# A change to a kernel

A Trainium2 kernel in Tile for eight cores. Each change is traced through the code before it is run; then its result is given, and at the end why.

## The inputs

From the reference program:

~~~python
D_MODEL = 2048
BATCH = 1
SEQ = 256
DEPTH = 1
N_MIXERS = 2
N_A = (DEPTH + N_MIXERS - 1) // N_MIXERS
N_B = DEPTH // N_MIXERS
HEAD_DIM = 64
N_MAPS = D_MODEL // HEAD_DIM
DA_HEADS = N_MAPS // 2
DA_VDIM = 2 * HEAD_DIM
SW_Q_HEADS = N_MAPS
SW_KV_HEADS = 4
SW_WINDOW = 128
BLOCK = 128
NUM_BUCKETS = 32
MAX_DISTANCE = 128
D_FF = 5632
CONV_WIDTH = 3
EPS = 1e-6
kernel_name = "hybrid_diffattn_swa_sink_convffn"
_drawn_inputs = setup_float32
def setup_float32(seed: int = 0) -> dict:
    key = jax.random.key(0)
    ks = jax.random.split(key, 23)
    def nrm(k, shape, scale):
        return jax.random.normal(k, shape, jnp.float32) * scale
    da_w = 2 * DA_HEADS * 2 * HEAD_DIM + DA_HEADS * DA_VDIM
    sw_w = (SW_Q_HEADS + 2 * SW_KV_HEADS) * HEAD_DIM
    return {
        "x": nrm(ks[0], (BATCH, SEQ, D_MODEL), 1.0),
        "rel_table": nrm(ks[1], (NUM_BUCKETS, N_MAPS), 0.5),
        "attn_norm_g": 1.0 + nrm(ks[2], (DEPTH, D_MODEL), 0.02),
        "ffn_norm_g": 1.0 + nrm(ks[3], (DEPTH, D_MODEL), 0.02),
        "da_w_qkv": nrm(ks[4], (N_A, D_MODEL, da_w), D_MODEL ** -0.5),
        "da_w_o": nrm(ks[5], (N_A, DA_HEADS * DA_VDIM, D_MODEL), (DA_HEADS * DA_VDIM) ** -0.5),
        "da_q_gain": 1.0 + nrm(ks[6], (N_A, HEAD_DIM), 0.02),
        "da_k_gain": 1.0 + nrm(ks[7], (N_A, HEAD_DIM), 0.02),
        "da_lam_q1": nrm(ks[8], (N_A, HEAD_DIM), 0.1),
        "da_lam_k1": nrm(ks[9], (N_A, HEAD_DIM), 0.1),
        "da_lam_q2": nrm(ks[10], (N_A, HEAD_DIM), 0.1),
        "da_lam_k2": nrm(ks[11], (N_A, HEAD_DIM), 0.1),
        "da_sub_gain": 1.0 + nrm(ks[12], (N_A, DA_VDIM), 0.02),
        "sw_w_qkv": nrm(ks[13], (N_B, D_MODEL, sw_w), D_MODEL ** -0.5),
        "sw_w_o": nrm(ks[14], (N_B, SW_Q_HEADS * HEAD_DIM, D_MODEL), (SW_Q_HEADS * HEAD_DIM) ** -0.5),
        "sw_q_gain": 1.0 + nrm(ks[15], (N_B, HEAD_DIM), 0.02),
        "sw_k_gain": 1.0 + nrm(ks[16], (N_B, HEAD_DIM), 0.02),
        "sw_sinks": nrm(ks[17], (N_B, SW_Q_HEADS), 1.0),
        "ffn_w_in": nrm(ks[18], (DEPTH, D_MODEL, 2 * D_FF), D_MODEL ** -0.5),
        "ffn_conv_w": nrm(ks[19], (DEPTH, CONV_WIDTH, 2 * D_FF), CONV_WIDTH ** -0.5),
        "ffn_conv_b": nrm(ks[20], (DEPTH, 2 * D_FF), 0.02),
        "ffn_w_out": nrm(ks[21], (DEPTH, D_FF, D_MODEL), D_FF ** -0.5),
    }
def setup_float32(seed=0):
    import zlib
    import numpy as np
    out = dict(_drawn_inputs(seed))
    spreads = {}
    factors = {'ffn_norm_g': 4.816,
     'da_q_gain': 3.904,
     'da_k_gain': 4.201,
     'da_lam_k1': 8.0,
     'da_lam_q2': 8.0,
     'da_sub_gain': 4.448,
     'ffn_conv_b': 4.697}
    for name, (base, spread) in spreads.items():
        noise = np.random.default_rng([zlib.crc32(name.encode()), seed]).standard_normal(out[name].shape)
        drawn = base * np.exp(spread * noise) if base else spread * noise
        out[name] = __import__('jax').numpy.asarray(drawn.astype(out[name].dtype))
    for name, factor in factors.items():
        out[name] = (out[name] * factor).astype(out[name].dtype)
    return out
def setup_inputs():
    return {k: jnp.asarray(v).astype(jnp.bfloat16) for k, v in setup_float32(0).items()}
~~~

## The kernel

This version passes the check below.

~~~python
import numpy as np
import ml_dtypes
import concourse.bass as bass
import concourse.tile as tile
from concourse import mybir
BF = mybir.dt.bfloat16
F32 = mybir.dt.float32
F16 = mybir.dt.float16
ACTF = mybir.ActivationFunctionType
ALU = mybir.AluOpType
AX = mybir.AxisListType
EPS = 1e-6
LAM_INIT = 0.2
GROUPS = [list(range(8))]
OUTSTANDING = 5
def input_shard_spec():
    ax = ("core_a", "core_b", "hbm")
    return {
        "rel_table": (None, ax),
        "ffn_norm_g": (None, ax),
        "da_w_o": (None, None, ax),
        "ffn_w_out": (None, None, ax),
    }
def _onehot_rev():
    d = 255 - np.arange(256)
    df = np.maximum(d, 1).astype(np.float32)
    large = 16 + (np.log(df / np.float32(16)) / np.float32(np.log(8.0)) * np.float32(16)).astype(np.int32)
    b = np.where(d < 16, d, np.minimum(large, 31))
    oh = np.zeros((32, 256), np.float32)
    oh[b, np.arange(256)] = 1.0
    return oh.astype(ml_dtypes.bfloat16)
def kernel(tc, ins, outs):
    nc = tc.nc
    out = outs[0]
    x = ins["x"]
    wqkv = ins["da_w_qkv"]
    w_in = ins["ffn_w_in"]
    act = nc.scalar.activation
    mm = nc.tensor.matmul
    SYNC = mybir.DependencyInfo(mybir.DependencyClass.Sync, mybir.DependencyReason.DATA)
    from contextlib import ExitStack
    with ExitStack() as es:
        sb = es.enter_context(tc.sbuf_pool(name="sb", bufs=1))
        wk2 = es.enter_context(tc.sbuf_pool(name="wk2", bufs=2))
        wp = es.enter_context(tc.sbuf_pool(name="wp", bufs=3))
        psz = es.enter_context(tc.psum_pool(name="psz", bufs=1))
        ps = es.enter_context(tc.psum_pool(name="ps", bufs=7))
        def bank(shape, dtype, name):
            return ps.tile(shape, dtype, name=name, tag="m")
        o_0 = [sb.tile([128, 8, 128], BF, name=f"o_0{h}") for h in range(2)]
        h_0 = [sb.tile([128, 8, 128], BF, name=f"h_0{cb}") for cb in range(2)]
        o_1 = sb.tile([128, 8, 2, 128], BF, name="o_1")
        h_1 = sb.tile([128, 8, 2, 128], BF, name="h_1")
        ssq_all = [sb.tile([8, 128], F32, name=f"ssq_all{t}") for t in range(2)]
        a_all = [[sb.tile([128, 8, 128], BF, name=f"a_all{j}_{t}") for t in range(2)] for j in range(5)]
        a_half = [sb.tile([128, 4, 128], BF, name=f"a_half_{t}") for t in range(2)]
        FIN = ((0, 0, 256), (1, 0, 192), (1, 192, 256))
        fin = [sb.tile([128, 8, 256], BF, name=f"fin{t}") for t in range(2)]
        landing = [fin[t][:, :, c0:c1] for t, c0, c1 in FIN]
        shared = [*o_0, o_1, *h_0, h_1, *ssq_all, *[b for a in a_all for b in a], *a_half]
        cc = es.enter_context(
            tc.collective(replica_groups=GROUPS, sems=len(shared) + len(FIN), shared_outs=[t[:] for t in shared] + [t[:] for t in fin])
        )
        sem_of = {id(t): s for t, s in zip(shared, cc.sems)}
        def gather_ap(s, dst, src, pattern="R p f -> S p R f", **kw):
            inc = cc.remote_dma_broadcast_einops(dst, src, remote_sem=s, repeat=pattern, **kw)
            cc.wait_inc(s, inc, acquire=[dst])
        def gather(dst, src, *args, **kw):
            gather_ap(sem_of[id(dst)], dst[:], src, *args, **kw)
        def gather2(dst, src):
            gather(dst, src, "R p b f -> S p R b f")
        es.enter_context(tc.manual_schedule(engines={mybir.EngineType.PE, mybir.EngineType.SP, mybir.EngineType.Activation, mybir.EngineType.DVE}))
        ones = sb.tile([128, 256], BF, name="ones")
        nc.vector.memset(ones[:], 1.0)
        ident = sb.tile([128, 128], BF, name="ident")
        nc.gpsimd.memset(ident[:], 0.0)
        nc.gpsimd.affine_select(out=ident[:], in_=ident[:], compare_op=ALU.not_equal, fill=1.0, base=0, pattern=[[-1, 128]], channel_multiplier=1)
        anti = sb.tile([128, 128], BF, name="anti")
        nc.gpsimd.memset(anti[:], 0.0)
        nc.gpsimd.affine_select(out=anti[:], in_=anti[:], compare_op=ALU.not_equal, fill=1.0, base=-127, pattern=[[1, 128]], channel_multiplier=1)
        rows1 = sb.tile([32, 128], BF, name="rows1")
        nc.vector.memset(rows1[:], 0.0)
        zt = psz.tile([128, 512], F32, name="zt", tag="z")
        def warm(n, cols=256):
            for _ in range(n):
                mm(zt[:, 0:cols], lhsT=ones[:, 0:128], rhs=ones[:, 0:cols], start=True, stop=True)
        nc.scalar.dma_start(out=rows1[0:16, :], in_=ins["attn_norm_g"][0, :].rearrange("(k p) -> k p", p=128))
        rel_sb = sb.tile([32, 4], BF, name="rel_sb")
        nc.scalar.dma_start(out=rel_sb[:], in_=ins["rel_table"][:, :])
        oh_d = nc.inline_tensor(_onehot_rev(), name="onehot_rev")
        oh = sb.tile([32, 256], BF, name="oh")
        nc.scalar.dma_start(out=oh[:], in_=oh_d[:, :])
        nc.scalar.preload_act_table_set("natural_log_exp_and_others")
        stream = []
        gate = []
        def load(dst, src):
            d = nc.sync.dma_start(out=dst, in_=src)
            if len(stream) >= OUTSTANDING:
                tc.add_manual_dep(d.ins, stream[-OUTSTANDING].ins.name, SYNC, reason="pace the weight stream")
            for g in gate:
                tc.add_manual_dep(d.ins, g.ins.name, SYNC, reason="leave the DMA engines to the exchange")
            stream.append(d)
        x_sb = [sb.tile([128, 2048], BF, name=f"x{t}") for t in range(2)]
        wq_sb, wk_sb, wv_sb = [wp.tile([128, 16, 256], BF, name=n, tag="w") for n in ("wq", "wk", "wv")]
        def load_x(t, hf):
            load(x_sb[t][:, hf * 1024:(hf + 1) * 1024], x[0, t * 128:(t + 1) * 128, hf * 1024:(hf + 1) * 1024])
        load_x(0, 0)
        load_x(0, 1)
        pid = nc.sync.partition_id()
        def load_w(w_sb, base, cs=range(4)):
            for c in cs:
                load(
                    w_sb[:, c * 4:(c + 1) * 4, :],
                    wqkv[0, c * 512:(c + 1) * 512, bass.ds(pid * 256 + base, 256)].rearrange("(k p) n -> p k n", p=128),
                )
        gr_d = nc.dram_tensor("gr_scratch", [4, 384], BF)
        gr_sb = sb.tile([4, 384], BF, name="gr_sb")
        btoe = sb.tile([128, 4, 256], BF, name="btoe")
        xs = sb.tile([128, 2, 256], BF, name="xs")
        wo_sb = sb.tile([128, 16, 256], BF, name="wo")
        wo_v = ins["da_w_o"][0].rearrange("(k p) n -> p k n", p=128)
        winA = sb.tile([128, 16, 512], BF, name="winA")
        winB = sb.tile([128, 16, 896], BF, name="winB")
        winH = sb.tile([128, 16, 128], BF, name="winH")
        w_in_v = w_in[0].rearrange("(k p) n -> p k n", p=128)
        wout_t = [wp.tile([128, 16, 256], BF, name=f"wout{j}", tag="w") for j in range(3)]
        wout_sb = [wout_t[j // 2][:, (j % 2) * 8:(j % 2) * 8 + 8, :] for j in range(5)]
        wouth_sb = wout_t[2][:, 8:12, :]
        w_out_v = ins["ffn_w_out"][0].rearrange("(r c) n -> c r n", c=704)
        def weights():
            for c in range(4):
                yield wo_sb[:, c * 4:(c + 1) * 4, :], wo_v[:, c * 4:(c + 1) * 4, :]
            for w_sb, off, n, width in ((winA, 0, 4, 256), (winB, 256, 2, 448)):
                for k in range(0, 16, n):
                    for g in range(2):
                        yield w_sb[:, k:k + n, g * width:(g + 1) * width], w_in_v[:, k:k + n, bass.ds(pid * 704 + g * 5632 + off, width)]
            for j in range(5):
                for q in range(2):
                    yield wout_sb[j][:, q * 4:(q + 1) * 4], w_out_v[j * 128:(j + 1) * 128, q * 4:(q + 1) * 4]
                    if j < 4:
                        r = j * 2 + q
                        yield wouth_sb[r * 16:(r + 1) * 16], ins["ffn_w_out"][0, r * 704 + 640:(r + 1) * 704].rearrange("(a p) n -> p a n", a=4)
        rest = weights()
        def load_next(n):
            for _, (dst, src) in zip(range(n), rest):
                load(dst, src)
        load_w(wq_sb, 0)
        rows1b = sb.tile([32, 128], BF, name="rows1b")
        nc.gpsimd.memset(rows1b[:], 0.0)
        for k, nm in ((0, "da_q_gain"), (1, "da_k_gain")):
            nc.gpsimd.dma_start(out=rows1b[k:k + 1, :].rearrange("o (t d) -> o t d", t=2), in_=ins[nm][0:1, :].unsqueeze(1).broadcast_to([1, 2, 64]))
        nc.gpsimd.dma_start(out=rows1b[2:3, :], in_=ins["da_sub_gain"][0:1, :])
        nc.gpsimd.dma_start(out=rows1b[3:5, :], in_=ins["ffn_norm_g"][0, :].rearrange("(k p) -> k p", p=128))
        lam_in = sb.tile([1, 4, 64], BF, name="lam_in")
        for k, nm in enumerate(("da_lam_q1", "da_lam_k1", "da_lam_q2", "da_lam_k2")):
            nc.gpsimd.dma_start(out=lam_in[:, k, :], in_=ins[nm][0:1, :])
        gpid = nc.gpsimd.partition_id()
        rows2 = sb.tile([64, 128], BF, name="rows2")
        nc.vector.memset(rows2[:], 0.0)
        cw, cb_ = ins["ffn_conv_w"], ins["ffn_conv_b"]
        for g in range(2):
            for tap in range(3):
                nc.gpsimd.dma_start(out=rows2[g * 20 + tap * 5: g * 20 + tap * 5 + 5, :], in_=cw[0, tap, bass.ds(gpid * 704 + g * 5632, 640)].rearrange("(j c) -> j c", c=128))
            nc.gpsimd.dma_start(out=rows2[g * 20 + 15:g * 20 + 20, :], in_=cb_[0, bass.ds(gpid * 704 + g * 5632, 640)].rearrange("(j c) -> j c", c=128))
            nc.gpsimd.dma_start(out=rows2[40:43, g * 64:(g + 1) * 64], in_=cw[0, :, bass.ds(gpid * 704 + g * 5632 + 640, 64)])
            nc.gpsimd.dma_start(out=rows2[43:44, g * 64:(g + 1) * 64], in_=cb_[0:1, bass.ds(gpid * 704 + g * 5632 + 640, 64)])
        bones = sb.tile([128, 128], BF, name="bones")
        nc.vector.memset(bones[:], 0.0)
        nc.vector.memset(bones[0:64, 0:64], 1.0 / 64)
        nc.vector.memset(bones[64:128, 64:128], 1.0 / 64)
        ones_f = sb.tile([8, 128], F32, name="ones_f")
        nc.vector.memset(ones_f[:], 1.0)
        eps_t = sb.tile([128, 2], F32, name="eps_t")
        nc.vector.memset(eps_t[:, 0:1], EPS)
        nc.vector.memset(eps_t[:, 1:2], EPS * EPS)
        nc.vector.memset(gr_sb[:], -1e30)
        ones_1 = sb.tile([1, 128], F32, name="ones_1")
        nc.vector.memset(ones_1[:], 1.0)
        conv_in = [sb.tile([128, 258], BF, name=f"conv_in{i}") for i in range(11)]
        for t_ in conv_in:
            nc.vector.memset(t_[:, 0:2], 0.0)
        cols1 = sb.tile([128, 32], F32, name="cols1")
        xT = [sb.tile([128, 16, 128], BF, name=f"xT{t}") for t in range(2)]
        scr = sb.tile([128, 1024], BF, name="scr")
        ssq4 = sb.tile([128, 2, 2], F32, name="ssq4")
        msx = sb.tile([128, 2], F32, name="msx")
        rx = sb.tile([128, 2], F32, name="rx")
        emx = sb.tile([128, 2, 128], BF, name="emx")
        def x_tr(t, c):
            pt = bank([128, 4, 128], BF, "pt")
            for k in range(4):
                nc.tensor.transpose(pt[:, k, :], x_sb[t][:, (c * 4 + k) * 128:(c * 4 + k + 1) * 128], ident[:])
            return pt
        def x_ev(t, c, pt, on_act):
            if on_act:
                for k in range(4):
                    act(xT[t][:, c * 4 + k, :], pt[:, k, :], ACTF.Copy, scale=cols1[:, c * 4 + k:c * 4 + k + 1])
            else:
                nc.vector.tensor_tensor(xT[t][:, c * 4:(c + 1) * 4, :], pt[:], cols1[:, c * 4:(c + 1) * 4].unsqueeze(2).broadcast_to([128, 4, 128]), ALU.mult)
        def x_squares(t, hfs=(0, 1)):
            for hf in hfs:
                act(scr[:], x_sb[t][:, hf * 1024:(hf + 1) * 1024], ACTF.Square, accum_out=ssq4[:, hf, t:t + 1])
        def x_stats(t):
            c = slice(t, t + 1)
            nc.vector.tensor_scalar(msx[:, c], ssq4[:, 0, c], ssq4[:, 1, c], 1.0 / 2048, ALU.add, ALU.mult)
            nc.vector.tensor_scalar(emx[:, t, :], ones[:, 0:128], msx[:, c], EPS, ALU.mult, ALU.mult)
        def x_rstd(t):
            c = slice(t, t + 1)
            act(rx[:, c], msx[:, c], ACTF.Ln, bias=eps_t[:, 0:1])
            act(rx[:, c], rx[:, c], ACTF.Exp, scale=-0.5)
        def proj(dst, w_sb, t, kts):
            for kt in kts:
                for h in range(2):
                    mm(dst[:, h, :], lhsT=w_sb[:, kt, h * 128:(h + 1) * 128], rhs=xT[t][:, kt, :], start=kt == 0 and h == 0, stop=kt == 15 and h == 1)
        pvv = [None, None]
        def proj_v(t, kts):
            for kt in kts:
                mm(pvv[t][:], lhsT=xT[t][:, kt, :], rhs=wv_sb[:, kt, :], start=kt == 0, stop=kt == 15)
        v_sb = [sb.tile([128, 256], BF, name=f"v_sb{t}") for t in range(2)]
        def v_copy(t):
            nc.vector.tensor_scalar(v_sb[t][:], pvv[t][:], rx[:, t:t + 1], None, ALU.mult)
        class Norm:
            def __init__(self, acc, t, gain, nm):
                self.acc, self.t, self.gain, self.nm = acc, t, gain, nm + str(t)
            def square(self):
                self.sq = sb.tile([128, 2, 128], BF, name="sq" + self.nm)
                act(self.sq[:], self.acc[:], ACTF.Square)
            def var(self):
                self.pv = bank([128, 2, 128], F32, "pv" + self.nm)
                mm(self.pv[:], lhsT=bones[:], rhs=self.sq[:], start=True, stop=False)
                for h in range(2):
                    mm(self.pv[:, h, :], lhsT=emx[:, self.t, :], rhs=ident[:], start=False, stop=h == 1)
            def rstd(self):
                self.rs = sb.tile([128, 2, 128], F32, name="rs" + self.nm)
                act(self.rs[:], self.pv[:], ACTF.Ln, bias=eps_t[:, 1:2])
                act(self.rs[:], self.rs[:], ACTF.Exp, scale=-0.5)
            def scale(self):
                n_ = sb.tile([128, 2, 128], F16, name="n" + self.nm)
                nc.vector.scalar_tensor_tensor(n_[:], self.acc[:], gains[:, self.gain:self.gain + 1], self.rs[:], ALU.mult, ALU.mult)
                return n_
        qn, kn = [None, None], [None, None]
        sc = [None, None]
        def score_bias(b):
            sc[b] = [bank([128, 2, 128 * (b + 1)], F32, f"s{b}_{m}") for m in range(2)]
            for m in range(2):
                for h in range(2):
                    mm(sc[b][m][:, h, :], lhsT=anti[:], rhs=btoe[:, 2 * h + m, 128 * (1 - b):256], start=h == 0, stop=False)
        def scores(b):
            for h in range(2):
                for kb in range(b + 1):
                    for m in range(2):
                        r = slice(m * 64, m * 64 + 64)
                        mm(sc[b][m][:, h, kb * 128:(kb + 1) * 128], lhsT=qn[b][r, h, :], rhs=kn[kb][r, h, :], start=False, stop=h == 1 and kb == b)
        zsum = [sb.tile([128, 4], F32, name=f"zsum{b}") for b in range(2)]
        nmax = [sb.tile([128, 4], F32, name=f"nmax{b}") for b in range(2)]
        zr = [sb.tile([128, 4], F32, name=f"zr{b}") for b in range(2)]
        pe = [sb.tile([128, 4, 128 * (b + 1)], BF, name=f"pe{b}") for b in range(2)]
        dg = [sb.tile([128, 4, 128], BF, name=f"dg{b}") for b in range(2)]
        def row_max(b):
            for m in range(2):
                nc.vector.tensor_reduce(nmax[b][:, 2 * m:2 * m + 2], sc[b][m][:], axis=AX.X, op=ALU.max, negate=True)
        def exps(b):
            for m in range(2):
                for h in range(2):
                    c = m * 2 + h
                    act(pe[b][:, c, :], sc[b][m][:, h, :], ACTF.Exp, bias=nmax[b][:, c:c + 1], accum_out=zsum[b][:, c:c + 1])
        def diags(b):
            nc.vector.reciprocal(zr[b][:], zsum[b][:])
            for h in range(2):
                act(dg[b][:, h, :], ident[:], ACTF.Copy, scale=zr[b][:, h:h + 1])
                nc.vector.tensor_scalar(dg[b][:, 2 + h, :], ident[:], zr[b][:, 2 + h:3 + h], nlam[:], ALU.mult, ALU.mult)
        po = [None, None]
        aT = [sb.tile([128, 2, b + 1, 128], BF, name=f"aT{b}") for b in range(2)]
        oT = [sb.tile([128, 2, 128], BF, name=f"oT{b}") for b in range(2)]
        ors = [sb.tile([128, 2, 128], F32, name=f"ors{b}") for b in range(2)]
        osq = [sb.tile([128, 2, 128], BF, name=f"osq{b}") for b in range(2)]
        def combine(b):
            pas = [bank([128, 2 - b, b + 1, 128], F32, f"pa{b}") for _ in range(b + 1)]
            for h in range(2):
                for kb in range(b + 1):
                    for m in range(2):
                        mm(pas[h * b][:, h * (1 - b), kb, :], lhsT=pe[b][:, 2 * m + h, kb * 128:(kb + 1) * 128], rhs=dg[b][:, 2 * m + h, :], start=m == 0, stop=m == 1)
            if b == 0:
                nc.vector.tensor_copy(aT[0][:], pas[0][:])
            else:
                for h in range(2):
                    nc.vector.tensor_copy(aT[1][:, h:h + 1], pas[h][:])
        def attend(b):
            po[b] = bank([128, 2, 128], F32, f"po{b}")
            for h in range(2):
                for kb in range(b + 1):
                    mm(po[b][:, h, :], lhsT=v_sb[kb][:, h * 128:(h + 1) * 128], rhs=aT[b][:, h, kb, :], start=kb == 0, stop=kb == b)
            for h in range(2):
                if b == 0:
                    act(osq[b][:, h, :], po[b][:, h, :], ACTF.Square)
            if b == 1:
                act(osq[b][:], po[b][:], ACTF.Square)
        def sub_norm(b):
            for hs in ((0,), (1,)) if b == 0 else ((0, 1),):
                sl = slice(hs[0], hs[-1] + 1)
                pov = bank([128, len(hs), 128], F32, f"pov{b}{hs[0]}")
                mm(pov[:], lhsT=ones[:, 0:128], rhs=osq[b][:, sl, :], start=True, stop=True)
                act(ors[b][:, sl, :], pov[:], ACTF.Ln, bias=eps_t[:, 0:1], scale=1.0 / 128)
                act(ors[b][:, sl, :], ors[b][:, sl, :], ACTF.Exp, scale=-0.5)
                g = nc.vector.scalar_tensor_tensor(oT[b][:, sl, :], po[b][:, sl, :], gains[:, 2:3], ors[b][:, sl, :], ALU.mult, ALU.mult)
                if b == 0:
                    gather(o_0[hs[0]], oT[b][:, hs[0], :])
                else:
                    gather2(o_1, oT[b][:])
            gate.append(g)
        hT = [sb.tile([128, 2, 128], BF, name=f"hT{t}") for t in range(2)]
        hsq = [sb.tile([128, 2, 128], BF, name=f"hsq{t}") for t in range(2)]
        gains = sb.tile([128, 8], F32, name="gains")
        def o_rhs(t, kt):
            return o_0[kt % 2][:, kt // 2, :] if t == 0 else o_1[:, kt // 2, kt % 2, :]
        def h_rhs(t, kt):
            return h_0[kt % 2][:, kt // 2, :] if t == 0 else h_1[:, kt // 2, kt % 2, :]
        def out_proj(t):
            ph = [bank([128, 128], F32, f"ph{t}{cb}") for cb in range(2)]
            for cb in range(2):
                mm(ph[cb][:], lhsT=xs[:, t, cb * 128:(cb + 1) * 128], rhs=ident[:], start=True, stop=False)
            for i in range(2):
                for cb in range(2):
                    for r in range(8):
                        kt = 2 * r + i
                        mm(ph[cb][:], lhsT=wo_sb[:, kt, cb * 128:(cb + 1) * 128], rhs=o_rhs(t, kt), start=False, stop=i == 1 and r == 7)
            hg = sb.tile([128, 2, 128], BF, name=f"hg{t}")
            for cb in range(2):
                g_ = nc.vector.tensor_scalar(hg[:, cb, :], ph[cb][:], gains[:, 3 + cb:4 + cb], None, ALU.mult)
                if t == 0:
                    gather(h_0[cb], hg[:, cb, :])
            if t == 1:
                gather2(h_1, hg[:])
            gate.append(g_)
            for cb in range(2):
                act(hsq[t][:, cb, :], ph[cb][:], ACTF.Square)
            for cb in range(2):
                act(hT[t][:, cb, :], ph[cb][:], ACTF.Copy)
        def row_sums(t):
            pss = bank([1, 128], F32, f"pss{t}")
            for cb in range(2):
                mm(pss[:], lhsT=ones[:, 0:1], rhs=hsq[t][:, cb, :], start=cb == 0, stop=cb == 1)
            ssq = sb.tile([1, 128], F32, name=f"ssq{t}")
            nc.vector.tensor_copy(ssq[:], pss[:])
            gather(ssq_all[t], ssq[:], "R p f -> S (R p) f")
        warm(8)
        pts = [x_tr(0, c) for c in range(2)]
        p1 = bank([128, 32], BF, "p1")
        nc.tensor.transpose(p1[:], rows1[:], ident[0:32, 0:32])
        nc.vector.tensor_copy(cols1[:], p1[:])
        x_ev(0, 0, pts[0], False)
        x_ev(0, 1, pts[1], True)
        pr = bank([4, 256], F32, "pr")
        mm(pr[:], lhsT=rel_sb[:], rhs=oh[:], start=True, stop=True)
        nc.vector.tensor_copy(gr_sb[:, 0:256], pr[:])
        load_w(wk_sb, 2048, range(1))
        nc.sync.dma_start(out=gr_d[:, :], in_=gr_sb[:])
        load_w(wk_sb, 2048, range(1, 4))
        base_ap = gr_d[:, :]
        nc.sync.dma_start(out=btoe[:], in_=bass.AP(base_ap.tensor, 0, [[1, 128], [384, 4], [1, 256]]))
        load_x(1, 0)
        load_x(1, 1)
        load_w(wv_sb, 4096)
        load(xs[:], x[0, :, bass.ds(pid * 256, 256)].rearrange("(t p) n -> p t n", p=128))
        load_next(6)
        for c in range(2, 4):
            x_ev(0, c, x_tr(0, c), False)
        x_squares(0)
        x_stats(0)
        pq = bank([128, 2, 128], F32, "pq0")
        proj(pq, wq_sb, 0, range(16))
        lsum = sb.tile([1, 2], F32, name="lsum")
        lprod = sb.tile([1, 2, 64], F32, name="lprod")
        for k in range(2):
            nc.vector.tensor_tensor(lprod[:, k, :], lam_in[:, 2 * k, :], lam_in[:, 2 * k + 1, :], ALU.mult)
        nc.vector.reduce_sum(lsum[:], lprod[:], axis=AX.X)
        act(lsum[:], lsum[:], ACTF.Exp)
        nlam1 = sb.tile([1, 1], F32, name="nlam1")
        nc.vector.tensor_tensor(nlam1[:], lsum[:, 1:2], lsum[:, 0:1], ALU.subtract)
        nc.vector.tensor_scalar(nlam1[:], nlam1[:], -LAM_INIT, None, ALU.add)
        p1b = bank([128, 32], BF, "p1b")
        nc.tensor.transpose(p1b[:], rows1b[:], ident[0:32, 0:32])
        nc.vector.tensor_copy(gains[:, 0:5], p1b[:, 0:5])
        nc.vector.tensor_scalar(gains[:, 0:1], gains[:, 0:1], 0.125, None, ALU.mult)
        nc.vector.tensor_scalar(gains[:, 2:3], gains[:, 2:3], 1.0 - LAM_INIT, None, ALU.mult)
        q0 = Norm(pq, 0, 0, "q")
        q0.square()
        pk = bank([128, 2, 128], F32, "pk0")
        proj(pk, wk_sb, 0, range(16))
        k0 = Norm(pk, 0, 1, "k")
        k0.square()
        plam = bank([128, 1], F32, "plam")
        mm(plam[:], lhsT=ones_1[:], rhs=nlam1[:], start=True, stop=True)
        nlam = sb.tile([128, 1], F32, name="nlam")
        nc.vector.tensor_copy(nlam[:], plam[:])
        q0.var()
        q0.rstd()
        k0.var()
        k0.rstd()
        qn[0] = q0.scale()
        pts = [x_tr(1, 0)]
        score_bias(0)
        warm(3)
        x_ev(1, 0, pts[0], False)
        kn[0] = k0.scale()
        x_squares(1, (0,))
        pts.append(x_tr(1, 1))
        scores(0)
        row_max(0)
        exps(0)
        x_ev(1, 1, pts[1], False)
        pts = [x_tr(1, c) for c in (2, 3)]
        x_ev(1, 2, pts[0], False)
        pq = bank([128, 2, 128], F32, "pq1")
        pvv[0] = bank([128, 256], F32, "pvv0")
        x_rstd(0)
        proj_v(0, range(0, 8))
        proj(pq, wq_sb, 1, range(0, 8))
        proj_v(0, range(8, 16))
        diags(0)
        x_squares(1, (1,))
        combine(0)
        v_copy(0)
        x_ev(1, 3, pts[1], False)
        x_stats(1)
        proj(pq, wq_sb, 1, range(8, 12))
        attend(0)
        proj(pq, wq_sb, 1, range(12, 16))
        q1 = Norm(pq, 1, 0, "q")
        pk = bank([128, 2, 128], F32, "pk1")
        sub_norm(0)
        load_next(3)
        q1.square()
        proj(pk, wk_sb, 1, range(0, 16))
        q1.var()
        q1.rstd()
        qn[1] = q1.scale()
        x_rstd(1)
        k1 = Norm(pk, 1, 1, "k")
        k1.square()
        pvv[1] = bank([128, 256], F32, "pvv1")
        proj_v(1, range(0, 6))
        k1.var()
        k1.rstd()
        kn[1] = k1.scale()
        proj_v(1, range(6, 8))
        out_proj(0)
        load_next(13)
        proj_v(1, range(8, 16))
        score_bias(1)
        scores(1)
        v_copy(1)
        row_max(1)
        row_sums(0)
        exps(1)
        p2 = bank([128, 64], BF, "p2")
        nc.tensor.transpose(p2[:], rows2[:], ident[0:64, 0:64])
        cols2 = sb.tile([128, 64], F32, name="cols2")
        nc.vector.tensor_copy(cols2[:], p2[:])
        diags(1)
        rB = sb.tile([128, 256], F32, name="rB")
        def row_stats(t):
            prs = bank([128, 128], F32, f"prs{t}")
            mm(prs[:], lhsT=ones_f[:], rhs=ssq_all[t][:], start=True, stop=True)
            act(rB[:, t * 128:(t + 1) * 128], prs[:], ACTF.Ln, bias=eps_t[:, 0:1], scale=1.0 / 2048)
            act(rB[:, t * 128:(t + 1) * 128], rB[:, t * 128:(t + 1) * 128], ACTF.Exp, scale=-0.5)
        def up(regions, t, kts, after=()):
            for kt in kts:
                if kt in after:
                    after[kt]()
                for dst, w_sb, col, first, last in regions:
                    mm(dst, lhsT=w_sb[:, kt, col:col + 128], rhs=h_rhs(t, kt), start=first and kt == 0, stop=last and kt == 15)
        COLS = [(winA, 0), (winA, 256), (winA, 128), (winA, 384), (winB, 0), (winB, 448), (winB, 128), (winB, 576), (winB, 256), (winB, 704), (winH, 0)]
        def regions(pu, blocks):
            return [(pu[:, i, :], *COLS[b], i == 0, i == len(blocks) - 1) for i, b in enumerate(blocks)]
        def tap(blk, k):
            if blk == 10:
                return cols2[:, 40 + k:41 + k]
            c = blk % 2 * 20 + k * 5 + blk // 2
            return cols2[:, c:c + 1]
        class Block:
            def __init__(self, j, t, pus):
                self.j, self.t, self.pus = j, t, pus
                self.blks = (10,) if j == 5 else (2 * j, 2 * j + 1)
                self.c = [sb.tile([128, 128], BF, name=f"c{j}_{t}_{i}") for i in range(len(pus))]
                self.lo = 2 + t * 128
            def s1(self):
                lo, t = self.lo, self.t
                for pu, blk, c1 in zip(self.pus, self.blks, self.c):
                    tt = conv_in[blk]
                    nc.vector.tensor_tensor(tt[:, lo:lo + 128], pu, rB[:, t * 128:(t + 1) * 128], ALU.mult)
                    act(c1[:], tt[:, lo:lo + 128], ACTF.Identity, scale=tap(blk, 2), bias=tap(blk, 3))
                return self
            def s2(self):
                for c1, blk in zip(self.c, self.blks):
                    for k in (1, 0):
                        nc.vector.scalar_tensor_tensor(c1[:], conv_in[blk][:, self.lo - 2 + k:self.lo + 126 + k], tap(blk, k), c1[:], ALU.mult, ALU.add)
                return self
            def silu(self):
                n = 64 if self.j == 5 else 128
                if self.j == 5:
                    self.up = wk2.tile([64, 128], BF, name="uph")
                    act(self.up[:], self.c[0][64:128, :], ACTF.Copy)
                else:
                    self.up = self.c[1]
                self.sg = wk2.tile([n, 128], BF, name="sg")
                act(self.sg[:], self.c[0][0:n, :], ACTF.Silu)
                return self
            def s3(self):
                j, t = self.j, self.t
                aj = sb.tile([64 if j == 5 else 128, 128], BF, name=f"aj{j}_{t}")
                nc.vector.tensor_tensor(aj[:], self.sg[:], self.up[:], ALU.mult)
                if j == 5:
                    gather(a_half[t], aj[:], "R (a p) f -> S (R p) a f", sizes={"a": 4})
                else:
                    gather(a_all[j][t], aj[:])
        def fin_1():
            sub_norm(1)
        pu = bank([128, 4, 128], F32, "puA0")
        up(regions(pu, (0, 1, 2, 3)), 0, (0, 2, 4, 6, 1, 3, 5, *range(7, 16)), {13: lambda: combine(1)})
        t0 = [Block(j, 0, (pu[:, 2 * j, :], pu[:, 2 * j + 1, :])) for j in range(2)]
        pu = bank([128, 4, 128], F32, "puB0")
        r0 = regions(pu, (4, 5, 6, 7))
        up(r0, 0, range(0, 6), {1: lambda: attend(1), 3: fin_1, 5: lambda: row_stats(0)})
        load_next(100)
        for b in t0:
            b.s1().s2()
        out_proj(1)
        for g in range(2):
            act(winH[:, :, g * 64:(g + 1) * 64], winB[:, :, g * 448 + 384:g * 448 + 448], ACTF.Copy)
        up(r0, 0, range(6, 16), {9: lambda: row_sums(1)})
        t0 += [Block(j, 0, (pu[:, 2 * j - 4, :], pu[:, 2 * j - 3, :])) for j in (2, 3)]
        pu = bank([128, 2, 128], F32, "puB1")
        up(regions(pu, (8, 9)), 0, range(16))
        t0.append(Block(4, 0, (pu[:, 0, :], pu[:, 1, :])))
        for b in t0[2:4]:
            b.s1().s2()
        row_stats(1)
        nc.scalar.preload_act_table(ACTF.Silu)
        t0[4].s1().s2()
        for b in t0[:4]:
            b.silu().s3()
        pu = bank([128, 1, 128], F32, "puB2")
        up(regions(pu, (10,)), 0, range(16))
        t0.append(Block(5, 0, (pu[:, 0, :],)))
        prev = t0[4].silu()
        todo = [t0[5]]
        for j in range(6):
            blks = (10,) if j == 5 else (2 * j, 2 * j + 1)
            pu = bank([128, len(blks), 128], F32, f"pu{j}")
            up(regions(pu, blks), 1, range(16))
            todo.append(Block(j, 1, [pu[:, i, :] for i in range(len(blks))]))
        for b in todo:
            b.s1()
            prev.s3()
            prev = b.s2().silu()
        prev.s3()
        for i, (t, c0, c1) in enumerate(FIN):
            pout = bank([128, c1 - c0], F32, f"pout{i}")
            for cb in range(2):
                lo, hi = max(c0, cb * 128), min(c1, cb * 128 + 128)
                if lo < hi:
                    mm(pout[:, lo - c0:hi - c0], lhsT=hT[t][:, cb, :], rhs=ident[:, lo - cb * 128:hi - cb * 128], start=lo == c0, stop=False)
            for j in range(5):
                for r in range(8):
                    mm(pout[:], lhsT=a_all[j][t][:, r, :], rhs=wout_sb[j][:, r, c0:c1], start=False, stop=False)
            for a in range(4):
                mm(pout[:], lhsT=a_half[t][:, a, :], rhs=wouth_sb[:, a, c0:c1], start=False, stop=a == 3)
            ob = sb.tile([128, c1 - c0], BF, name=f"ob{i}")
            nc.vector.tensor_copy(ob[:], pout[:])
            gather_ap(cc.sems[len(shared) + i], landing[i], ob[:])
            if i != 1:
                nc.sync.dma_start(out=out[0, t * 128:(t + 1) * 128, :].rearrange("p (r n) -> p r n", r=8), in_=fin[t][:])
~~~

## The check

Each version is built for the chip and then run in the instruction-level simulator with its race detector on. The run must end, and the outputs must be finite and agree with the reference within bounds. A version can fail by a data race, a semaphore race, a deadlock, NaN or inf, wrong values, a read of memory that it has not written, or a refusal by the build. The simulator fills memory that was never written with NaN and refuses most reads of bytes that still belong to an earlier tile. Tile gives a tile its slot at its first write; tiles of one tag take their slots in the order in which the code first writes them, while other ready work may be reordered; a deadlock over slots is found when the kernel is built. The race detector takes semaphore waits and drains, with what follows from them, as order. Queue order serves between TensorE's matmuls and transposes, except in the row-tile case below; on another engine it does not order a compute instruction's write after an earlier compute instruction's read, whatever the distance. It also counts as data races, when nothing orders them, two engines on one PSUM bank and 32-partition quadrant, reads included; two matmuls from different row tiles of one tiling mode into one bank and quadrant; and two Pool instructions in which different Q7 cores both read or both write the same 16 partitions, the cores being counted from each operand's start partition. A wait on an engine's compute instruction covers its earlier compute instructions. Most reads of SBUF or PSUM bytes last written under another tensor's name are refused, padding included.

## Change 1, to the kernel above

~~~diff
--- before.py
+++ after.py
@@ -47,17 +47,15 @@
         ps = es.enter_context(tc.psum_pool(name="ps", bufs=7))
         def bank(shape, dtype, name):
             return ps.tile(shape, dtype, name=name, tag="m")
-        o_0 = [sb.tile([128, 8, 128], BF, name=f"o_0{h}") for h in range(2)]
-        h_0 = [sb.tile([128, 8, 128], BF, name=f"h_0{cb}") for cb in range(2)]
-        o_1 = sb.tile([128, 8, 2, 128], BF, name="o_1")
-        h_1 = sb.tile([128, 8, 2, 128], BF, name="h_1")
+        o_all = [[sb.tile([128, 8, 128], BF, name=f"o_all{t}{h}") for h in range(2)] for t in range(2)]
+        h_all = [[sb.tile([128, 8, 128], BF, name=f"h_all{t}{cb}") for cb in range(2)] for t in range(2)]
         ssq_all = [sb.tile([8, 128], F32, name=f"ssq_all{t}") for t in range(2)]
         a_all = [[sb.tile([128, 8, 128], BF, name=f"a_all{j}_{t}") for t in range(2)] for j in range(5)]
         a_half = [sb.tile([128, 4, 128], BF, name=f"a_half_{t}") for t in range(2)]
         FIN = ((0, 0, 256), (1, 0, 192), (1, 192, 256))
         fin = [sb.tile([128, 8, 256], BF, name=f"fin{t}") for t in range(2)]
         landing = [fin[t][:, :, c0:c1] for t, c0, c1 in FIN]
-        shared = [*o_0, o_1, *h_0, h_1, *ssq_all, *[b for a in a_all for b in a], *a_half]
+        shared = [*o_all[0], *o_all[1], *h_all[0], *h_all[1], *ssq_all, *[b for a in a_all for b in a], *a_half]
         cc = es.enter_context(
             tc.collective(replica_groups=GROUPS, sems=len(shared) + len(FIN), shared_outs=[t[:] for t in shared] + [t[:] for t in fin])
         )
@@ -67,8 +65,6 @@
             cc.wait_inc(s, inc, acquire=[dst])
         def gather(dst, src, *args, **kw):
             gather_ap(sem_of[id(dst)], dst[:], src, *args, **kw)
-        def gather2(dst, src):
-            gather(dst, src, "R p b f -> S p R b f")
         es.enter_context(tc.manual_schedule(engines={mybir.EngineType.PE, mybir.EngineType.SP, mybir.EngineType.Activation, mybir.EngineType.DVE}))
         ones = sb.tile([128, 256], BF, name="ones")
         nc.vector.memset(ones[:], 1.0)
@@ -290,31 +286,23 @@
             for h in range(2):
                 for kb in range(b + 1):
                     mm(po[b][:, h, :], lhsT=v_sb[kb][:, h * 128:(h + 1) * 128], rhs=aT[b][:, h, kb, :], start=kb == 0, stop=kb == b)
+            act(osq[b][:], po[b][:], ACTF.Square)
+        def sub_norm(b):
+            pov = bank([128, 2, 128], F32, f"pov{b}")
+            mm(pov[:], lhsT=ones[:, 0:128], rhs=osq[b][:], start=True, stop=True)
             for h in range(2):
-                if b == 0:
-                    act(osq[b][:, h, :], po[b][:, h, :], ACTF.Square)
-            if b == 1:
-                act(osq[b][:], po[b][:], ACTF.Square)
-        def sub_norm(b):
-            for hs in ((0,), (1,)) if b == 0 else ((0, 1),):
-                sl = slice(hs[0], hs[-1] + 1)
-                pov = bank([128, len(hs), 128], F32, f"pov{b}{hs[0]}")
-                mm(pov[:], lhsT=ones[:, 0:128], rhs=osq[b][:, sl, :], start=True, stop=True)
-                act(ors[b][:, sl, :], pov[:], ACTF.Ln, bias=eps_t[:, 0:1], scale=1.0 / 128)
-                act(ors[b][:, sl, :], ors[b][:, sl, :], ACTF.Exp, scale=-0.5)
-                g = nc.vector.scalar_tensor_tensor(oT[b][:, sl, :], po[b][:, sl, :], gains[:, 2:3], ors[b][:, sl, :], ALU.mult, ALU.mult)
-                if b == 0:
-                    gather(o_0[hs[0]], oT[b][:, hs[0], :])
-                else:
-                    gather2(o_1, oT[b][:])
+                act(ors[b][:, h, :], pov[:, h, :], ACTF.Ln, bias=eps_t[:, 0:1], scale=1.0 / 128)
+                act(ors[b][:, h, :], ors[b][:, h, :], ACTF.Exp, scale=-0.5)
+                g = nc.vector.scalar_tensor_tensor(oT[b][:, h, :], po[b][:, h, :], gains[:, 2:3], ors[b][:, h, :], ALU.mult, ALU.mult)
+                gather(o_all[b][h], oT[b][:, h, :])
             gate.append(g)
         hT = [sb.tile([128, 2, 128], BF, name=f"hT{t}") for t in range(2)]
         hsq = [sb.tile([128, 2, 128], BF, name=f"hsq{t}") for t in range(2)]
         gains = sb.tile([128, 8], F32, name="gains")
         def o_rhs(t, kt):
-            return o_0[kt % 2][:, kt // 2, :] if t == 0 else o_1[:, kt // 2, kt % 2, :]
+            return o_all[t][kt % 2][:, kt // 2, :]
         def h_rhs(t, kt):
-            return h_0[kt % 2][:, kt // 2, :] if t == 0 else h_1[:, kt // 2, kt % 2, :]
+            return h_all[t][kt % 2][:, kt // 2, :]
         def out_proj(t):
             ph = [bank([128, 128], F32, f"ph{t}{cb}") for cb in range(2)]
             for cb in range(2):
@@ -327,10 +315,7 @@
             hg = sb.tile([128, 2, 128], BF, name=f"hg{t}")
             for cb in range(2):
                 g_ = nc.vector.tensor_scalar(hg[:, cb, :], ph[cb][:], gains[:, 3 + cb:4 + cb], None, ALU.mult)
-                if t == 0:
-                    gather(h_0[cb], hg[:, cb, :])
-            if t == 1:
-                gather2(h_1, hg[:])
+                gather(h_all[t][cb], hg[:, cb, :])
             gate.append(g_)
             for cb in range(2):
                 act(hsq[t][:, cb, :], ph[cb][:], ACTF.Square)
@@ -362,13 +347,28 @@
         load_x(1, 1)
         load_w(wv_sb, 4096)
         load(xs[:], x[0, :, bass.ds(pid * 256, 256)].rearrange("(t p) n -> p t n", p=128))
-        load_next(6)
+        load_next(4)
         for c in range(2, 4):
             x_ev(0, c, x_tr(0, c), False)
         x_squares(0)
         x_stats(0)
         pq = bank([128, 2, 128], F32, "pq0")
         proj(pq, wq_sb, 0, range(16))
+        p1b = bank([128, 32], BF, "p1b")
+        nc.tensor.transpose(p1b[:], rows1b[:], ident[0:32, 0:32])
+        nc.vector.tensor_copy(gains[:, 0:5], p1b[:, 0:5])
+        nc.vector.tensor_scalar(gains[:, 0:1], gains[:, 0:1], 0.125, None, ALU.mult)
+        nc.vector.tensor_scalar(gains[:, 2:3], gains[:, 2:3], 1.0 - LAM_INIT, None, ALU.mult)
+        q0 = Norm(pq, 0, 0, "q")
+        q0.square()
+        pk = bank([128, 2, 128], F32, "pk0")
+        proj(pk, wk_sb, 0, range(0, 4))
+        q0.var()
+        q0.rstd()
+        proj(pk, wk_sb, 0, range(4, 16))
+        qn[0] = q0.scale()
+        k0 = Norm(pk, 0, 1, "k")
+        k0.square()
         lsum = sb.tile([1, 2], F32, name="lsum")
         lprod = sb.tile([1, 2, 64], F32, name="lprod")
         for k in range(2):
@@ -378,32 +378,17 @@
         nlam1 = sb.tile([1, 1], F32, name="nlam1")
         nc.vector.tensor_tensor(nlam1[:], lsum[:, 1:2], lsum[:, 0:1], ALU.subtract)
         nc.vector.tensor_scalar(nlam1[:], nlam1[:], -LAM_INIT, None, ALU.add)
-        p1b = bank([128, 32], BF, "p1b")
-        nc.tensor.transpose(p1b[:], rows1b[:], ident[0:32, 0:32])
-        nc.vector.tensor_copy(gains[:, 0:5], p1b[:, 0:5])
-        nc.vector.tensor_scalar(gains[:, 0:1], gains[:, 0:1], 0.125, None, ALU.mult)
-        nc.vector.tensor_scalar(gains[:, 2:3], gains[:, 2:3], 1.0 - LAM_INIT, None, ALU.mult)
-        q0 = Norm(pq, 0, 0, "q")
-        q0.square()
-        pk = bank([128, 2, 128], F32, "pk0")
-        proj(pk, wk_sb, 0, range(16))
-        k0 = Norm(pk, 0, 1, "k")
-        k0.square()
+        score_bias(0)
+        k0.var()
+        k0.rstd()
+        pts = [x_tr(1, 0)]
         plam = bank([128, 1], F32, "plam")
         mm(plam[:], lhsT=ones_1[:], rhs=nlam1[:], start=True, stop=True)
         nlam = sb.tile([128, 1], F32, name="nlam")
+        warm(2)
+        kn[0] = k0.scale()
         nc.vector.tensor_copy(nlam[:], plam[:])
-        q0.var()
-        q0.rstd()
-        k0.var()
-        k0.rstd()
-        qn[0] = q0.scale()
-        pts = [x_tr(1, 0)]
-        score_bias(0)
-        warm(3)
-        x_ev(1, 0, pts[0], False)
-        kn[0] = k0.scale()
-        x_squares(1, (0,))
+        x_ev(1, 0, pts[0], True)
         pts.append(x_tr(1, 1))
         scores(0)
         row_max(0)
@@ -411,48 +396,50 @@
         x_ev(1, 1, pts[1], False)
         pts = [x_tr(1, c) for c in (2, 3)]
         x_ev(1, 2, pts[0], False)
-        pq = bank([128, 2, 128], F32, "pq1")
         pvv[0] = bank([128, 256], F32, "pvv0")
         x_rstd(0)
-        proj_v(0, range(0, 8))
-        proj(pq, wq_sb, 1, range(0, 8))
-        proj_v(0, range(8, 16))
+        proj_v(0, range(0, 12))
         diags(0)
-        x_squares(1, (1,))
+        x_ev(1, 3, pts[1], False)
         combine(0)
+        x_squares(1, (0,))
+        proj_v(0, range(12, 16))
         v_copy(0)
-        x_ev(1, 3, pts[1], False)
-        x_stats(1)
-        proj(pq, wq_sb, 1, range(8, 12))
+        pq = bank([128, 2, 128], F32, "pq1")
+        proj(pq, wq_sb, 1, range(0, 4))
         attend(0)
-        proj(pq, wq_sb, 1, range(12, 16))
-        q1 = Norm(pq, 1, 0, "q")
-        pk = bank([128, 2, 128], F32, "pk1")
+        proj(pq, wq_sb, 1, range(4, 8))
         sub_norm(0)
         load_next(3)
+        x_squares(1, (1,))
+        x_stats(1)
+        proj(pq, wq_sb, 1, range(8, 16))
+        q1 = Norm(pq, 1, 0, "q")
         q1.square()
-        proj(pk, wk_sb, 1, range(0, 16))
+        pk = bank([128, 2, 128], F32, "pk1")
+        proj(pk, wk_sb, 1, range(0, 10))
         q1.var()
         q1.rstd()
         qn[1] = q1.scale()
-        x_rstd(1)
+        out_proj(0)
+        load_next(11)
+        proj(pk, wk_sb, 1, range(10, 16))
         k1 = Norm(pk, 1, 1, "k")
         k1.square()
         pvv[1] = bank([128, 256], F32, "pvv1")
-        proj_v(1, range(0, 6))
+        proj_v(1, range(0, 5))
+        x_rstd(1)
         k1.var()
         k1.rstd()
         kn[1] = k1.scale()
-        proj_v(1, range(6, 8))
-        out_proj(0)
-        load_next(13)
-        proj_v(1, range(8, 16))
         score_bias(1)
+        proj_v(1, range(5, 11))
         scores(1)
-        v_copy(1)
         row_max(1)
         row_sums(0)
         exps(1)
+        proj_v(1, range(11, 16))
+        v_copy(1)
         p2 = bank([128, 64], BF, "p2")
         nc.tensor.transpose(p2[:], rows2[:], ident[0:64, 0:64])
         cols2 = sb.tile([128, 64], F32, name="cols2")
@@ -517,15 +504,16 @@
         def fin_1():
             sub_norm(1)
         pu = bank([128, 4, 128], F32, "puA0")
-        up(regions(pu, (0, 1, 2, 3)), 0, (0, 2, 4, 6, 1, 3, 5, *range(7, 16)), {13: lambda: combine(1)})
+        up(regions(pu, (0, 1, 2, 3)), 0, (0, 2, 4, 6, 1, 3, 5, *range(7, 16)), {11: lambda: combine(1)})
         t0 = [Block(j, 0, (pu[:, 2 * j, :], pu[:, 2 * j + 1, :])) for j in range(2)]
         pu = bank([128, 4, 128], F32, "puB0")
         r0 = regions(pu, (4, 5, 6, 7))
-        up(r0, 0, range(0, 6), {1: lambda: attend(1), 3: fin_1, 5: lambda: row_stats(0)})
-        load_next(100)
+        up(r0, 0, range(0, 6), {0: lambda: attend(1), 2: fin_1, 5: lambda: row_stats(0)})
+        load_next(4)
         for b in t0:
             b.s1().s2()
         out_proj(1)
+        load_next(100)
         for g in range(2):
             act(winH[:, :, g * 64:(g + 1) * 64], winB[:, :, g * 448 + 384:g * 448 + 448], ACTF.Copy)
         up(r0, 0, range(6, 16), {9: lambda: row_sums(1)})
~~~

### Trace

1. Hunks in order.
- Buffers: `o_0`, `o_1`, `h_0`, `h_1` become `o_all[t][h]` and `h_all[t][cb]`, each `[128, 8, 128]` BF; `shared` and the semaphore count follow.
- `gather2` is removed.
- `attend`/`sub_norm`: one whole Square; one `pov` bank `[128, 2, 128]`; a per-`h` Ln, Exp, DVE multiply and gather for both `b`.
- `o_rhs`/`h_rhs`: one indexing for both `t`.
- `out_proj`: a gather per `cb` for both `t`.
- Start of block 0: `load_next(6)` becomes 4; `p1b`/`gains` move up; `q0.var` sits between `wk` matmuls; `score_bias(0)` moves ahead of `k0.var`; `plam` moves; `x_ev(1, 0)` goes to ACT.
- Block 1: `pvv`, `pq`, `pk`, `x_squares`, `x_stats`, `x_rstd` and `out_proj(0)` are reordered; 13 loads become 11.
- Tail: `combine(1)` at 11, `attend(1)` at 0, `fin_1` at 2; `load_next(4)` before `out_proj(1)` and `load_next(100)` after it.

2. Buffers and semaphores. Old `o_1` holds 8·2·128 elements per partition; the two new tiles hold 2·(8·128). SBUF is unchanged. `shared` was 2+1+2+1+2+10+2 = 20 and is now 4+4+2+10+2 = 22. With `len(FIN)` = 3 there are 25 semaphores instead of 23. The zip `for t, s in zip(shared, cc.sems)` gives each tile its own, and the FIN ones start at `cc.sems[len(shared) + i]`, so indices 22 to 24 exist. The Trainium skill's overview gives 256 semaphores per core; how many the builder leaves for a collective is not printed, but two more is a small step. Does any wait meet another gather's increment? Each of the 22 tiles is the destination of exactly one `gather`: `o_all` four times (b, h), `h_all` four times (t, cb). No.

3. Indices. `o_rhs(t, kt)` gives `o_all[t][kt % 2][:, kt // 2, :]`. For kt=0 it is head 0 of rank 0; kt=7 is head 1 of rank 3; kt=15 is head 1 of rank 7. `wo_sb[:, kt]` holds rows kt·128, that is rank kt//2, head kt%2. The old t=1 form selected `[kt // 2, kt % 2]`, the same value. `h_rhs` is alike. The `gather` pattern `"R p f -> S p R f"` puts rank R at `[:, R, :]`, matching `kt // 2`.

4. `sub_norm`. `pov` is 2·128·4 = 1024 bytes, in one bank. One matmul with `start=True` writes both halves, and only ACT reads them. DVE reads `po[b][:, h, :]`, another bank. Can DVE's `po` read meet ACT's Square on `po`? Square produces `osq`, which feeds `pov`, then `ors`, then the DVE instruction; the chain orders them. The h=0 gather reads `oT[b][:, 0, :]` while DVE may write `oT[b][:, 1, :]`: disjoint bytes. `g` after the loop is the h=1 instruction, which lies later on DVE than h=0. `hg[:, cb, :]` splits in the same way for the t=1 gathers.

5. Early values. `gains[:, 0:5]` is written from `p1b` before `q0.scale()`; `rows1b` is memset and its rows loaded on the Pool queue before that in the code. `emx[:, 0]` is written by `x_stats(0)` ahead of `q0.var()`. `nlam` is copied from `plam` before `diags(0)`. `nlam1` comes from the `lsum` chain, which still stands before `mm(plam[:], ...)`. `btoe` is loaded before `score_bias(0)`. `pq0` is read by ACT's Square and then by DVE's scale, linked through `sq`, `pv` and `rs`. Closed.

6. `x_ev(1, 0, pts[0], True)` runs four ACT copies from a BF PSUM tile to `xT[1]` with `scale=cols1[...]`, a `[128,1]` operand. The skill's PSUM page lets ScalarE read PSUM at any dtype. `cols1` is an early DVE copy.

7. Block 1 values. `x_squares(1, (0,))` precedes `x_squares(1, (1,))`, and `x_stats(1)` follows both, so `ssq4[:, 0:2, 1]` is filled. `emx[:, 1]` then exists before `q1.var()`. `x_rstd(1)` precedes `v_copy(1)`. `xT[1]` chunk 3 is evacuated by `x_ev(1, 3)` before the first `proj(pq, wq_sb, 1, ...)`. Splits: pq 0–4, 4–8, 8–16; pk 0–10, 10–16; pvv[0] 0–12, 12–16; pvv[1] 0–5, 5–11, 11–16. Each covers 16 exactly, with start and stop on the ends. Interleaved groups are in separate banks, so no `start` clears another group's bits. `v_copy(0)` follows `x_rstd(0)` and precedes `attend(0)`; `v_copy(1)` precedes `attend(1)`.

8. Do the seven slots of tag `m` suffice in code order? First part: `pq0`, `p1b` (freed by its copy), `pk0`, `pvq0`: 3 live. After `qn[0]` only `pk0` is left. `score_bias(0)` gives 3, `pvk0` 4 and then 3, `pt` 4, `plam` 5; `kn[0]`, the `nlam` copy and `x_ev(1, 0)` bring it to 2 (the score banks). `x_tr(1, 1)` makes 3. After `exps(0)` and the evacuation: 0.

9. Middle part: two `pt`; then `pt13`, `pvv0`; `pa0` with `pvv0` 2; `pq1`, `po0`, `pov0` 3. Later `pk1`, `pq1`, `pvq1` 3; `pk1`, `ph00`, `ph01` 3; `pk1`, `pvv1`, `pvk1` 3; `pvv1`, two score banks, `pss0` 4. Tail: `puA0` plus two `pa1` 3. `attend(1)` at kt=0 runs before `puB0`'s first matmul: `puA0`, `po1`, `puB0`, `pov1` 4; then `prs0` after `po1`, `pov1` free; `puB0`, `ph10`, `ph11` 3. The maximum is 5, so every needed release precedes the first write wanting it.

10. Weight stream. Entries: `wo` 4, `winA` 8, `winB` 16, `wout` 18, in all 46. `load_next(4)` covers `wo`, needed by `out_proj(0)`. Then 3+11 brings 18: all of `winA` (4–11) and `winB` entries 12–17, k = 0, 2, 4 for both g, so kt 0–5. Does `up(r0, 0, range(0, 6))` read past that? It stops at kt=5: exact. `load_next(4)` reaches kt 9, and `load_next(100)` brings the rest before the `winH` copies, which read all 16 kt, and before `up(r0, 0, range(6, 16))`. No read comes before its write.

11. Gate cycle? Loads after `out_proj(1)` also wait for its `g_`. That DVE instruction needs `ph`, which needs `wo_sb`, `xs` and the peers' `o_all[1]`; these depend on `sub_norm(1)`, before which nothing needs a late load. The ACT Squares and copies of `out_proj(1)` stand ahead of the `winH` copies on ACT. `winH` waits for loads that wait only for `g_`, earlier work and the pacing of older loads. `wout` tiles take `w` slots after the last `wq`, `wk`, `wv` reads, all earlier on PE. No cycle.

12. Cross-core hazards: each tile of `shared` is written once per run and by one gather. The removed `gather2` takes its `o_1` and `h_1` semaphores with it, and no reader keeps the old names. `combine(1)` at 11 follows `diags(1)`; `attend(1)` follows `aT[1]`; `row_stats(0)` at 5 precedes the first `s1`.

13. Weighing. The riskiest access is `up(r0, 0, range(0, 6))` with 18 entries issued, closed by `load_next(11)` after 4 and 3. Next is the later load group, closed by `out_proj(1)` needing no `winB`. The residue is the builder's unprinted semaphore limit. The forecast is a pass.

Verdict before the run: it passes the check (chance of passing: 90 in 100).

### Result

The version passed the check.

## Why change 1 passed

A near version read memory that it had not written, or went out of bounds:

~~~text
concourse.bass_interp.WorkerFailure: Worker process crashed during simulation: 2 (exit code 1), 3 (exit code 1)
Worker 2 raised RuntimeError: Attempt to read data for sbuf tensor winB_173 (id: 46) accessed memory that's uninitialized
(The other workers' errors are in this exception's `raised`, and on stderr.)
~~~

From that version to this one:

~~~diff
--- before.py
+++ after.py
@@ -423,5 +423,5 @@
         qn[1] = q1.scale()
         out_proj(0)
-        load_next(10)
+        load_next(11)
         proj(pk, wk_sb, 1, range(10, 16))
         k1 = Norm(pk, 1, 1, "k")
~~~

The place that could most easily break is how much of `winB` has been issued when block 0 first reads it. `weights()` yields 4 `wo` pieces, then 8 `winA` pieces, then 16 `winB` pieces of two k-tiles and one half (`g`, gate or up) each.

Before `up(r0, 0, range(0, 6), ...)`, the changed code calls `load_next(4)`, `load_next(3)` and `load_next(11)`: 18 pieces. The last six are `winB` at k = 0, 2 and 4, both halves, so kt 0 to 5 are written. The loop stops at kt 5.

The near version had `load_next(10)`, 17 pieces. The missing one is k = 4, g = 1. `up(r0, ...)` reads it through the regions `(winB, 448)` and `(winB, 576)` at kt 4 and 5. The next `load_next(4)` stands after that loop, so in code order the read comes first. The message names an uninitialized read of `winB_173` but no instruction. This loop holds the only reads of `winB` ahead of the loads that follow it, and kt 4 is where it first touches the missing piece.

The rule is the check's refusal of memory the version has not written. The following `load_next(4)` and `load_next(100)` fill the rest before the `winH` copies and `up(r0, 0, range(6, 16), ...)`.

On a chip. No chip run of this version is shown, and a pass in the simulator leaves that open.

The trace in hindsight. The forecast was right. Step 10 decided it: its count of 18 pieces, "exact" at kt 5, leaves no piece to spare, and the near version was one piece short.

Step 9 is false in "The maximum is 5". In the last block loop, `todo` holds `puB2` from `t0[5]` and then `pu0` to `pu5`, all written before the first `b.s1()` of `for b in todo`. That is seven live banks, exactly `bufs=7`. The change leaves those lines alone.

Step 2 left open how many semaphores the builder allows a collective; that part rested on a limit not printed, and the result shows that 25 are accepted.

To carry over. When a change re-splits a paced weight stream into different `load_next` counts, count the pieces issued before each reader and compare them with the last k-tile and half that the reader touches; one piece short is a read of unwritten memory.
